# Operand storage for the last adaLN modulation rows, and its ordering across the end of the mixer phase

A Trainium2 kernel in raw Bass, reviewed for correctness before it was run.

## The reference

~~~python
import jax, jax.numpy as jnp
from jax import lax
import numpy as np
D_MODEL = 1024
BATCH = 1
SEQ = 2048
DEPTH = 1
D_MIX = D_MODEL
D_CONV = D_MIX // 2
D_REC = D_MIX - D_CONV
CONV_WIDTH = 31
REC_EXPAND = 128
REC_HEADS = D_REC // REC_EXPAND
REC_DK = REC_EXPAND
REC_DV = D_REC // REC_HEADS
CHUNK = 64
D_IN = 2 * D_CONV + 4 * D_REC
IN_SPLITS = (D_CONV, 2 * D_CONV, 2 * D_CONV + D_REC, 2 * D_CONV + 2 * D_REC, 2 * D_CONV + 3 * D_REC)
N_GROUPS = 4
EXPERTS_PER_GROUP = 8
N_EXPERTS = N_GROUPS * EXPERTS_PER_GROUP
TOP_K = 2
D_EXPERT = D_MODEL // 4
EXPERT_BLOCK = 128
EPS = 1e-6
kernel_name = "hybrid_conv_hgrn2_hmoe_adaln"
def rms_norm(x, gain):
    xf = x.astype(jnp.float32)
    y = xf * lax.rsqrt(jnp.mean(xf * xf, axis=-1, keepdims=True) + EPS)
    return (y * gain.astype(jnp.float32)).astype(x.dtype)
def layer_norm(x, gain, bias):
    xf = x.astype(jnp.float32)
    mu = jnp.mean(xf, axis=-1, keepdims=True)
    xc = xf - mu
    y = xc * lax.rsqrt(jnp.mean(xc * xc, axis=-1, keepdims=True) + EPS)
    return (y * gain.astype(jnp.float32) + bias.astype(jnp.float32)).astype(x.dtype)
def conv_module(val, gate, dw_kernel, dw_bias, ln_gain, ln_bias):
    u = val * jax.nn.sigmoid(gate)
    u = lax.conv_general_dilated(
        u, dw_kernel[:, None, :].astype(u.dtype), window_strides=(1,),
        padding=[(CONV_WIDTH - 1, 0)],
        dimension_numbers=('NWC', 'WIO', 'NWC'),
        feature_group_count=D_CONV) + dw_bias.astype(u.dtype)
    u = layer_norm(u, ln_gain, ln_bias)
    return jax.nn.silu(u)
def hgrn2(q, f_logit, i, g, lb, norm_gain):
    B, S, _ = q.shape
    N = S // CHUNK
    out_dtype = q.dtype
    f32 = jnp.float32
    qf = jax.nn.silu(q.astype(f32))
    forget = lb + (1.0 - lb) * jax.nn.sigmoid(f_logit.astype(f32))
    k = 1.0 - forget
    log_f = jnp.log(forget)
    def heads(t, d):
        return t.reshape(B, N, CHUNK, REC_HEADS, d).transpose(0, 3, 1, 2, 4)
    qh, kh, lfh = heads(qf, REC_DK), heads(k, REC_DK), heads(log_f, REC_DK)
    vh = heads(i.astype(f32), REC_DV)
    b = jnp.cumsum(lfh, axis=3)
    b_last = b[:, :, :, -1:, :]
    q_dec = qh * jnp.exp(b)
    k_inv = kh * jnp.exp(-b)
    scores = jnp.einsum('bhncd,bhnsd->bhncs', q_dec, k_inv)
    causal = jnp.tril(jnp.ones((CHUNK, CHUNK), dtype=bool))
    scores = jnp.where(causal, scores, 0.0)
    o_intra = jnp.einsum('bhncs,bhnse->bhnce', scores, vh)
    k_end = kh * jnp.exp(b_last - b)
    chunk_state = jnp.einsum('bhncd,bhnce->nbhde', k_end, vh)
    chunk_decay = jnp.exp(b_last[:, :, :, 0, :]).transpose(2, 0, 1, 3)
    def step(state, inp):
        d_state, a = inp
        return state * a[..., None] + d_state, state
    s0 = jnp.zeros((B, REC_HEADS, REC_DK, REC_DV), f32)
    _, s_prev = lax.scan(step, s0, (chunk_state, chunk_decay))
    o_inter = jnp.einsum('bhncd,nbhde->bhnce', q_dec, s_prev)
    o = rms_norm(o_intra + o_inter, norm_gain)
    o = o.transpose(0, 2, 3, 1, 4).reshape(B, S, D_REC)
    return (o * jax.nn.silu(g.astype(f32))).astype(out_dtype)
def hier_moe(h, w_rg, b_rg, w_re, b_re, w_gate, w_up, w_down):
    B, S, D = h.shape
    T = B * S
    dt = h.dtype
    ht = h.reshape(T, D)
    f32 = jnp.float32
    group_p = jax.nn.softmax((ht @ w_rg).astype(f32) + b_rg.astype(f32), axis=-1)
    g_prob, g_idx = lax.top_k(group_p, 1)
    e_logit = ((ht @ w_re).astype(f32) + b_re.astype(f32)).reshape(T, N_GROUPS, EXPERTS_PER_GROUP)
    e_logit = jnp.take_along_axis(e_logit, g_idx[:, :, None], axis=1)[:, 0]
    e_p = jax.nn.softmax(e_logit, axis=-1)
    e_prob, e_local = lax.top_k(e_p, TOP_K)
    e_prob = e_prob / jnp.sum(e_prob, axis=-1, keepdims=True)
    weights = (g_prob * e_prob).reshape(-1)
    expert_ids = (g_idx * EXPERTS_PER_GROUP + e_local).reshape(-1)
    A = T * TOP_K
    token_ids = jnp.arange(A) // TOP_K
    order = jnp.argsort(expert_ids)
    sorted_e = expert_ids[order]
    sorted_tok = token_ids[order]
    counts = jnp.bincount(expert_ids, length=N_EXPERTS)
    padded = (counts + EXPERT_BLOCK - 1) // EXPERT_BLOCK * EXPERT_BLOCK
    pad_end = jnp.cumsum(padded)
    pad_start = pad_end - padded
    start = jnp.cumsum(counts) - counts
    dest = pad_start[sorted_e] + (jnp.arange(A) - start[sorted_e])
    n_rows = -(-A // EXPERT_BLOCK) * EXPERT_BLOCK + N_EXPERTS * EXPERT_BLOCK
    n_blocks = n_rows // EXPERT_BLOCK
    x_pad = jnp.zeros((n_rows, D), dt).at[dest].set(ht[sorted_tok])
    block_start = jnp.arange(n_blocks) * EXPERT_BLOCK
    block_expert = jnp.minimum(jnp.sum(block_start[:, None] >= pad_end[None, :], axis=1), N_EXPERTS - 1)
    def expert_block(args):
        xb, e = args
        hb = jax.nn.silu(xb @ w_gate[e]) * (xb @ w_up[e])
        return hb @ w_down[e]
    y_pad = lax.map(expert_block, (x_pad.reshape(n_blocks, EXPERT_BLOCK, D), block_expert))
    y_sorted = y_pad.reshape(n_rows, D)[dest] * weights[order][:, None].astype(dt)
    out = jnp.zeros((T, D), dt).at[sorted_tok].add(y_sorted)
    return out.reshape(B, S, D)
def setup_inputs(seed: int = 0) -> dict:
    key = jax.random.key(seed)
    ks = jax.random.split(key, 24)
    nrm = jax.random.normal
    f32 = jnp.float32
    L, D = DEPTH, D_MODEL
    return {
        "x": nrm(ks[0], (BATCH, SEQ, D), f32),
        "c": nrm(ks[1], (BATCH, D), f32),
        "w_ada": nrm(ks[2], (L, D, 6 * D), f32) * (0.5 * D ** -0.5),
        "b_ada": nrm(ks[3], (L, 6 * D), f32) * 0.01,
        "g_pre_mix": 1.0 + 0.01 * nrm(ks[4], (L, D), f32),
        "g_post_mix": 1.0 + 0.01 * nrm(ks[5], (L, D), f32),
        "w_in": nrm(ks[6], (L, D, D_IN), f32) * D ** -0.5,
        "dw_kernel": nrm(ks[7], (L, CONV_WIDTH, D_CONV), f32) * CONV_WIDTH ** -0.5,
        "dw_bias": nrm(ks[8], (L, D_CONV), f32) * 0.01,
        "conv_ln_gain": 1.0 + 0.01 * nrm(ks[9], (L, D_CONV), f32),
        "conv_ln_bias": nrm(ks[10], (L, D_CONV), f32) * 0.01,
        "lb_logits": nrm(ks[11], (L + 1, D_REC), f32) * 0.1,
        "rec_norm_gain": 1.0 + 0.01 * nrm(ks[12], (L, REC_DV), f32),
        "w_out": nrm(ks[13], (L, D_MIX, D), f32) * D_MIX ** -0.5,
        "g_pre_ffn": 1.0 + 0.01 * nrm(ks[14], (L, D), f32),
        "g_post_ffn": 1.0 + 0.01 * nrm(ks[15], (L, D), f32),
        "w_router_group": nrm(ks[16], (L, D, N_GROUPS), f32) * D ** -0.5,
        "b_router_group": nrm(ks[17], (L, N_GROUPS), f32) * 0.01,
        "w_router_expert": nrm(ks[18], (L, D, N_EXPERTS), f32) * D ** -0.5,
        "b_router_expert": nrm(ks[19], (L, N_EXPERTS), f32) * 0.01,
        "w_gate": nrm(ks[20], (L, N_EXPERTS, D, D_EXPERT), f32) * D ** -0.5,
        "w_up": nrm(ks[21], (L, N_EXPERTS, D, D_EXPERT), f32) * D ** -0.5,
        "w_down": nrm(ks[22], (L, N_EXPERTS, D_EXPERT, D), f32) * D_EXPERT ** -0.5,
    }
def reference(x, c, w_ada, b_ada, g_pre_mix, g_post_mix, w_in, dw_kernel, dw_bias,
              conv_ln_gain, conv_ln_bias, lb_logits, rec_norm_gain, w_out, g_pre_ffn,
              g_post_ffn, w_router_group, b_router_group, w_router_expert, b_router_expert,
              w_gate, w_up, w_down):
    cond = jax.nn.silu(c)
    lb_table = jnp.cumsum(jax.nn.softmax(lb_logits.astype(jnp.float32), axis=0), axis=0)
    for l in range(DEPTH):
        mod = (cond @ w_ada[l] + b_ada[l])[:, None, :]
        sh1, sc1, gt1, sh2, sc2, gt2 = jnp.split(mod, 6, axis=-1)
        h = rms_norm(x, g_pre_mix[l]) * (1.0 + sc1) + sh1
        proj = h @ w_in[l]
        cv, cg, q, f, i, g = jnp.split(proj, IN_SPLITS, axis=-1)
        y_conv = conv_module(cv, cg, dw_kernel[l], dw_bias[l], conv_ln_gain[l], conv_ln_bias[l])
        y_rec = hgrn2(q, f, i, g, lb_table[l], rec_norm_gain[l])
        y = jnp.concatenate([y_conv, y_rec], axis=-1) @ w_out[l]
        x = x + gt1 * rms_norm(y, g_post_mix[l])
        h = rms_norm(x, g_pre_ffn[l]) * (1.0 + sc2) + sh2
        y = hier_moe(h, w_router_group[l], b_router_group[l], w_router_expert[l],
                     b_router_expert[l], w_gate[l], w_up[l], w_down[l])
        x = x + gt2 * rms_norm(y, g_post_ffn[l])
    return x
_drawn_inputs = setup_inputs
def setup_inputs(seed=0):
    import zlib
    import numpy as np
    out = dict(_drawn_inputs(seed))
    spreads = {}
    factors = {'g_post_mix': 3.306,
     'dw_bias': 2.996,
     'conv_ln_gain': 3.862,
     'conv_ln_bias': 3.623,
     'lb_logits': 3.434,
     'rec_norm_gain': 3.389,
     'g_post_ffn': 8.0,
     'b_router_expert': 2.958}
    for name, (base, spread) in spreads.items():
        noise = np.random.default_rng([zlib.crc32(name.encode()), seed]).standard_normal(out[name].shape)
        drawn = base * np.exp(spread * noise) if base else spread * noise
        out[name] = __import__('jax').numpy.asarray(drawn.astype(out[name].dtype))
    for name, factor in factors.items():
        out[name] = (out[name] * factor).astype(out[name].dtype)
    return out
~~~

## The kernel before

This version failed with a data race:

~~~text
RaceCondition: Single-core race (core 0)
WRITE(logits) without proper synchronization with prior op READ(logits) which is PE instruction #4383, but this WRITE is only synchronized with PE instructions through #4377.
Prior Instruction I-5367 :  PE Matmult out=[dt.float32@pS_set+16384:[[512, 32], [1, 512]]] in=[dt.float32@win_set+2560:[[6144, 128], [1, 512]], dt.float32@logits_set+448:[[576, 128], [1, 32]]] start_tensor_calc=False stop_tensor_calc=True tile_size=(128, 32) tile_position=(0, 32)  update:S[ada_used]++1
Current Instruction I-9331 : DVE TensorTensor wait:S[logit_ready]>=14 out=[dt.float32@logits_set+468:[[576, 128], [1, 36]]] in=[dt.float32@bank2_set:[[512, 128], [1, 36]], dt.float32@brow_set:[[36, 128], [1, 36]]] op=AluOpType.add  update:S[logit_saved]++1
~~~

Parts that the change does not touch are left out, as marked.

~~~python
import concourse.bass as bass
from concourse import mybir
from contextlib import ExitStack
F32 = mybir.dt.float32
F32R = mybir.dt.float32r
I32 = mybir.dt.int32
U32 = mybir.dt.uint32
BF16 = mybir.dt.bfloat16
ALU = mybir.AluOpType
ACT = mybir.ActivationFunctionType
AX = mybir.AxisListType
P = 128
D = 1024
KD = D // P
SEQ = 2048
DC = 512
NCH = DC // P
NH = 4
CW = 31
HALO = CW - 1
T = 512
NB = SEQ // T
NT = T // P
CH = 64
NTILES = SEQ // P
NG, NEG = 4, 8
NE = NG * NEG
FE = 256
NR = NG + NE
EPS = 1e-6
NBLK = 64
MINBLK = 2 * SEQ // P
WSLOTS = 3
TAB = NBLK + 2
VEC = {}
# ... lines 36 to 41 left out
NVEC = _at
def wait(eng, sem, value):
    if isinstance(value, int) and value <= 0:
        return
    eng.wait_ge(sem, value)
def wait_apart(eng, sem, value, passed):
# ... lines 48 to 60 left out
def mixer_phase(nc, ap, c):
    with ExitStack() as ctx:
        sb = lambda n, s, d=F32: ctx.enter_context(nc.sbuf_tensor(n, s, d))
        def sem(n):
            c.mixer_sems.append(ctx.enter_context(nc.semaphore(n)))
            return c.mixer_sems[-1]
        col = lambda n, k: c.cols[:, VEC[n][0] + k:VEC[n][0] + k + 1]
        def overlaid(name, shape):
            with nc.sbuf_tensor(name, shape, F32) as values:
                pass
            return values, sb(name + "_operand", shape, F32R)
        hT_high, hT, hT_rest = c.hT_high, c.hT, c.hT_rest
        NSLOT = 3
# ... lines 74 to 97 left out
        early = c.logits[:].rearrange("p t n -> p (t n)")
        cond = c.cols[:, VEC["c"][0]:VEC["c"][1]]
        mod, lbt = early[:, KD:7 * KD], early[:, 7 * KD:7 * KD + 4 * NCH].rearrange("p (a n) -> p a n", a=4)
        bank = [ctx.enter_context(nc.psum_tensor(f"bank{i}", [P, 512], F32)) for i in range(4)]
        pS = ctx.enter_context(nc.psum_tensor("pS", [P, 512], F32))
        pO = ctx.enter_context(nc.psum_tensor("pO", [P, 512], F32))
        bank += [pS, pO]
        pD = ctx.enter_context(nc.psum_tensor("pD", [P, 512], F32))
        pT = ctx.enter_context(nc.psum_tensor("pT", [P, 512], F32))
        vec_in, mask_step, turned, cols_ready, cond_ready = (
            sem(n) for n in ("vec_in", "mask_step", "turned", "cols_ready", "cond_ready"))
        lb_in = sem("lb_in")
        ada_in = [sem(f"ada_in{i}") for i in range(4)] + [sem(f"ada_late_in{i}") for i in range(3)]
        route_in, act_passed = sem("route_in"), sem("act_passed")
        ada_used, ada_cols_done, scale1_ready, mod_ready = (
            sem(n) for n in ("ada_used", "ada_cols_done", "scale1_ready", "mod_ready"))
        GROUP = P // 4
        cond_wide = early[:, 8 * NR:8 * NR + KD * GROUP].rearrange("p (k n) -> p k n", k=KD)
        EARLY_VECS, SPLIT_VEC = ("c", "b_ada", "g_pre_mix"), VEC["g_pre_mix"][1]
        ROW_ORDER = (0, 1, 2, 3, 6, 7, 8, 9, 4, 5, 10, 11)
        rows_done = lambda p: (ada_used, 4 * (ROW_ORDER.index(p) + 1))
        mod_step, diag_ready, row_done, bias_ready = (
            sem(n) for n in ("mod_step", "diag_ready", "row_done", "bias_ready"))
        x_in = [sem(f"x_in{i}") for i in range(NT)]
        x_landed = lambda t, i: (x_in[i], 16) if t == 0 else (x_in[i % 2], 16 + 32 * (t - 1) + 16 * (i // 2 + 1))
        win_in = [sem(f"win_in{i}") for i in range(NSLOT)]
        wo_in = sem("wo_in")
        res_in = [sem("res_in0"), sem("res_in1")]
        x_rstd, x_normed, xT_ready, hT_ready = sem("x_rstd"), sem("x_normed"), sem("xT_ready"), sem("hT_ready")
        hT_raw, hT_split, high_ready, rest_ready = (sem("hT_raw0"), sem("hT_raw1")), sem("hT_split"), sem("high_ready"), sem("rest_ready")
        proj_ready = sem("proj_ready")
        gate_sig, u_ready = sem("gate_sig"), sem("u_ready")
        q_parts, g_parts, v_ready = sem("q_parts"), sem("g_parts"), sem("v_ready")
# ... lines 131 to 147 left out
        CONV_STEPS, MASK_STEPS = NCH * CW + 2 * NCH, 12
# ... lines 149 to 151 left out
        NPIECE = 12
        GATE, Q, FG, VI, GG = DC, 2 * DC, 3 * DC, 4 * DC, 5 * DC
        PIECES = [((j * P, P), (GATE + j * P, P)) for j in range(NCH)]
        PIECES += [((Q + j * P, P), (FG + j * P, P)) for j in range(NH)]
        PIECES += [((VI + j * 256, 256),) for j in range(2)] + [((GG + j * 256, 256),) for j in range(2)]
        AU = 2 * NPIECE
        MODS, ADA_PIECES = 6, 12
        ada_slot = [wo[:, 0:4], wo[:, 4:8]] + [heads_buf[:, 2 * i:2 * i + 2].rearrange("p a (b n) -> p (a b) n", n=D) for i in range(2)]
        ada_slot.append(win[:, 0:2].rearrange("p a (b n) -> p (a b) n", n=D))
        slot_of = lambda p: p if p < 4 else 4 if p >= 10 else p % 2
        by_column = lambda p: (win[:, 0:2] if p == 10 else c.x1_early[:, 4:8] if p == 11 else heads_buf[:, 2 * p - 4:2 * p - 2]).rearrange(
            "p a (b n) -> p (a b) n", n=512)
        ADA_TURN = {6: 1, 7: 1, 8: 2, 9: 2, 4: 3, 5: 3, 10: 1, 11: 2}
# ... lines 165 to 167 left out
        def load_ada(eng, p):
            m, half = p // 2, p % 2
            if m in (1, 5):
                eng.dma_start(by_column(p), ap["w_ada"][0, :, m * D + half * 512:m * D + (half + 1) * 512]
                              .rearrange("(k p) n -> p k n", p=P)).then_inc(ada_load(p)[0], 16)
                return
            eng.dma_start(ada_slot[slot_of(p)], ap["w_ada"][0, half * 512:(half + 1) * 512, m * D:(m + 1) * D]
                          .rearrange("(k p) n -> p k n", p=P)).then_inc(ada_load(p)[0], 16)
# ... lines 176 to 186 left out
        def win_bytes(t, j):
            per_block = sum(16 * len(PIECES[i]) for i in range(NPIECE) if i % NSLOT == j % NSLOT)
            return t * per_block + sum(16 * len(PIECES[i]) for i in range(j + 1) if i % NSLOT == j % NSLOT)
        tile_no = lambda t, w: t * NT - 2 + w
        def present(kind, at, t):
            if kind in TILE_WORK:
                return at[0] >= (2 if t == 0 else 0) and (t < NB or at[0] < 2)
            if kind in NEXT_WORK:
                return t < NB - 1
            if kind in FIRST_WORK:
                return t == 0
            if kind in LAST_WORK:
                return t == NB
            return t < NB
        TILE_WORK = ("y", "r", "l", "ysum", "x1sum", "rin", "ynorm", "x1norm", "logit")
        NEXT_WORK = ("T", "piece", "xsum", "raw", "high", "split", "xnorm", "input", "rest")
        FIRST_WORK = ("ada", "gaterow", "columns", "rows", "bias", "mods", "gains", "row", "bcopy")
        LAST_WORK = ("late", "last", "group", "expert")
        def bank_of(unit, t):
            kind, i, half = unit
            if kind == "T":
                return 2 * (1 if i == 3 else i) + half if t < 0 else 2 + half
            return i % 4 if kind == "A" else 2 * (i % 2) + half
        place = lambda kind, i, half, t: bank[bank_of((kind, i, half), t)]
        def reader(unit, t):
            kind, i, half = unit
            if kind == "T":
                return hT_raw[half], (t + 1) * NT + i + 1
            if kind == "y":
                return y_normed, 2 * tile_no(t, i) + half + 1
            if kind == "r":
                return rin_ready, 2 * tile_no(t, i) + half + 1
            if kind == "l":
                return logit_saved, tile_no(t, i) + 1
            n = i
            if n < 8:
                return u_ready, t * NCH + n // 2 + 1
            if n < 16:
                return q_parts, (t * NH + (n - 8) // 2) * 3 + 2 + n % 2
            if n < 20:
                return v_ready, t * 4 + (n - 16) + 1
            return g_parts, t * 4 + (n - 20) + 1
        @block.sync
        def _(sp):
# ... lines 231 to 249 left out
            for j in range(2):
                load_piece(0, j)
            for t in range(NB):
                if t > 0:
                    for j in range(2):
# ... lines 255 to 257 left out
                for j in range(2, NPIECE):
                    load_piece(t, j)
            sp.wait_ge(proj_ready, NB * AU)
            load_ada(sp, 10)
            sp.wait_ge(ada_in[6], 16)
# ... lines 263 to 269 left out
        def _(pool):
            def load_residual(t, w):
                pool.dma_start(xres[:, w % 2], x_d[tile_no(t, w) * P:tile_no(t, w) * P + P, :]).then_inc(res_in[w % 2], 16)
            def clear_y(g):
                pool.dma_start(ap["y"][g * P:(g + 1) * P, :].rearrange("p (a n) -> p a n", n=64),
                               c.zeros[:].unsqueeze(1).to_broadcast([P, D // 64, 64])).then_inc(y_cleared, 16)
            def store(t, ws):
                if t < NB:
                    pool.wait_ge(proj_ready, (t + 1) * AU)
                else:
# ... lines 280 to 284 left out
                for w in ws:
# ... lines 286 to 290 left out
                    pool.dma_start(xn_d[rows, :], xres[:, w % 2]).then_inc(xn_stored[w % 2], 16)
                    if t < NB:
                        clear_y(g)
                        if t == NB - 1 and w < 3:
                            clear_y(NTILES - 2 + w)
                    if w + 2 in ws:
# ... lines 297 to 301 left out
            ch.step(nc.gpsimd.affine_select(out=c.ident[:], in_=c.ident[:], compare_op=ALU.not_equal, fill=1.0,
                                            base=0, pattern=[[-1, P]], channel_multiplier=1))
            ch.link(nc.gpsimd.memset(cond_wide[:, 0:KD], 0.0))
            ch.step(nc.gpsimd.memset(c.ones[:], 1.0))
            ch.step(nc.gpsimd.memset(c.causal[:], 1.0))
            ch.step(nc.gpsimd.memset(c.restart[:], 1.0))
            ch.step(nc.gpsimd.memset(c.epsc[:], EPS))
            ch.sync()
# ... lines 310 to 312 left out
            ch.step(nc.gpsimd.memset(c.causal[0:CH, CH:P], 0.0))
            ch.step(nc.gpsimd.memset(c.restart[:].rearrange("p (n k) -> p n k", k=CH)[:, :, 0:1], 0.0))
            ch.step(nc.gpsimd.memset(c.zeros[:], 0.0))
            ch.step(nc.gpsimd.iota(c.first8[:], [[1, NEG]], base=0, channel_multiplier=0, allow_small_or_imprecise_dtypes=True))
# ... lines 317 to 329 left out
            pool.dma_start(wo[:], ap["w_out"][0].rearrange("(k p) n -> p k n", p=P)).then_inc(wo_in, 16)
            for t in range(NB + 1):
                store(t, [w for w in range(NT) if present("y", (w,), t)])
            for s in x1_stored + xn_stored:
                pool.wait_ge(s, NB * 32)
            pool.wait_ge(y_cleared, (NTILES + 1) * 16)
        @block.tensor
        def _(pe):
            taken = {4: (cols_ready, 2), 5: (cols_ready, 2)}
            def take(kind, i, half, t):
# ... lines 340 to 342 left out
                taken[n] = reader((kind, i, half), t)
                return bank[n]
            def turn_in(t, i):
                pe.wait_ge(x_normed, t * NT + i + 1)
# ... lines 347 to 352 left out
            def ada_row(outs, p):
                pe.wait_ge(*ada_load(p))
                half = p % 2
                for r in range(2):
                    for k in range(4):
                        last = nc.tensor.matmul(outs[r][k * GROUP:(k + 1) * GROUP, :], cond_wide[:, 4 * half + k, :],
                                                ada_slot[slot_of(p)][:, k, r * 512:(r + 1) * 512], start=half == 0,
                                                stop=half == 1, skip_group_check=True)
                        if r == 1:
                            last.then_inc(ada_used, 1)
            def ada_row_part(out, p):
                pe.wait_ge(*ada_load(p))
                for k in range(KD):
                    last = nc.tensor.matmul(out[k % 4 * GROUP:(k % 4 + 1) * GROUP, :], cond_wide[:, k, :], by_column(p)[:, k, :],
                                            start=k < 4, stop=k >= 4, skip_group_check=True)
                    if k >= 4:
                        last.then_inc(ada_used, 1)
            def late_rows():
                ada_row((pS, pO), 6)
                ada_row((pS, pO), 7)
            def ada_columns(m):
                if m != 1:
                    pe.wait_ge(row_saved, {0: 2, 3: 6, 4: 8, 2: 10, 5: 12}[m])
                out = {1: pD[:, 0:KD], 4: bank[1][:, 0:KD], 2: bank[0][:, 0:KD], 5: pS[:, 0:KD]}.get(m, pT[:, m * KD:(m + 1) * KD])
                for j in range(KD):
                    if m == 1 and j % 4 == 0:
                        pe.wait_ge(row_saved, 3 + j // 4)
                    last = nc.tensor.matmul(out[:, j:j + 1], ada_acc[m][:, j * P:(j + 1) * P], c.ones[:, 0:1],
                                            start=True, stop=True, skip_group_check=True)
                last.then_inc(ada_cols_done, 1)
            def ada_half(half):
                if half == 0:
                    for n in range(2):
                        pe.wait_ge(*taken[n])
                ada_row(bank[0:2], 8 + half)
            def gate_half(half):
                if half == 0:
                    pe.wait_ge(row_saved, 8)
                ada_row(bank[0:2], 4 + half)
            def late_half(half):
                pe.wait_ge(*((masked, NB * NT), (o_saved, NB * NT))[half])
                ada_row_part((pS, pO)[half], 10 + half)
            def middle_columns():
                ada_columns(4)
                ada_columns(2)
            def piece_half(t, n):
                j, half = n // 2, n % 2
                high, rest = piece_view(win_high[:, j % NSLOT]), piece_view(win_rest[:, j % NSLOT])
                pe.wait_ge(rest_ready, t * NPIECE + j + 1)
                if n == 0:
                    pe.wait_ge(hT_ready, (t + 1) * NT)
                out = take("A", n, 0, t)
                if j < 8:
                    cols = slice(half * P, (half + 1) * P)
# ... lines 407 to 419 left out
            def first_quarter(n, s):
                pe.wait_ge(rest_ready, 1)
                pe.wait_ge(hT_ready, 2 * s + 2)
                out = take("A", n, 0, 0) if s == 0 else place("A", n, 0, 0)
                high, rest = piece_view(win_high[:, 0]), piece_view(win_rest[:, 0])
                cols, tok = slice(n * P, (n + 1) * P), slice(s * 256, (s + 1) * 256)
# ... lines 426 to 474 left out
            def scores(t, i):
                tok = slice(i * P, (i + 1) * P)
                if i == 0:
                    pe.wait_ge(exp_used, (t + 1) * 3 * NH)
                    pe.wait_ge(centred, (t + 1) * NCH)
                    if t == 0:
                        pe.wait_ge(mod_ready, 1)
                    wait(pe, yT_rec, t * NT)
                else:
# ... lines 484 to 552 left out
            FIRST = [("mean",), ("ada", 0), ("ada", 1), ("T", 0), ("var",), ("gaterow", 0), ("A", 0), ("gaterow", 1), ("T", 1), ("B", 0), ("O", 0), ("T", 2),
# ... lines 554 to 557 left out
            MIDDLE = [("y", 0, 0), ("T", 0), ("mean",), ("T", 1), ("y", 0, 1), ("T", 2), ("var",), ("T", 3), ("y", 1, 0),
# ... lines 559 to 562 left out
            FINAL = [("y", 0, 0), ("mean",), ("y", 0, 1), ("var",), ("y", 1, 0), ("y", 1, 1), ("A", 0), ("B", 0), ("O", 0),
# ... lines 564 to 566 left out
            TAIL = [("late", 0), ("late", 1), ("y", 0, 0), ("y", 0, 1), ("y", 1, 0), ("y", 1, 1), ("last",), ("r", 0), ("l", 0), ("r", 1), ("l", 1)]
# ... lines 568 to 616 left out
        def _(act):
            A = nc.scalar.activation
# ... lines 619 to 694 left out
            def save_row(rows, p, columns, parts=(0, 1)):
                act.wait_ge(*rows_done(p))
                wait(act, ada_cols_done, columns)
                for r in parts:
                    A(ada_acc[p // 2][:, r * 512:(r + 1) * 512], rows[r][:], ACT.Copy).then_inc(row_saved, 1)
# ... lines 700 to 713 left out
            def y_sums(t, w):
                g = tile_no(t, w)
                ch = Chain(act, a_out, 7 * g)
                if w < 2:
                    act.wait_ge(proj_ready, min(t + 1, NB) * AU)
                s = sums[:, 8 + 2 * (w % 2):10 + 2 * (w % 2)]
                r = sums[:, 12 + w % 2:13 + w % 2]
# ... lines 721 to 741 left out
            def router_in(t, w):
                g = tile_no(t, w)
                act.wait_ge(x1_stored[w % 2], t * 32 + 16 * (w // 2))
                for half in range(2):
                    act.wait_ge(rT_ready, 2 * g + half + 1)
                    A(yt[:, w % 2, half * 512:(half + 1) * 512], place("r", w, half, t)[:], ACT.Copy).then_inc(rin_ready, 1)
            def squares(t, k):
                act.wait_ge(centred, t * NCH + k + 1)
# ... lines 750 to 780 left out
            FIRST = [("ln", 0), ("ln", 1), ("ln", 2), ("end", 0), ("exps", 0), ("xsum", 0), ("ln", 3), ("sq", 0), ("exps", 1),
# ... lines 782 to 788 left out
            MIDDLE = [("ln", 0), ("xsum", 0), ("xsum", 1), ("ln", 1), ("ln", 2), ("raw", 0), ("end", 0), ("exps", 0), ("xsum", 2),
# ... lines 790 to 796 left out
            FINAL = [("ln", 0), ("ln", 1), ("ln", 2), ("end", 0), ("exps", 0), ("sq", 0), ("sq", 1), ("sq", 2), ("sq", 3),
# ... lines 798 to 802 left out
            TAIL = [("late", 0), ("late", 1), ("ysum", 0), ("x1sum", 0), ("ysum", 1), ("rin", 0), ("x1sum", 1), ("rin", 1)]
# ... lines 804 to 822 left out
            A(cond_wide[:, 0:KD, 0:1], cond.unsqueeze(2), ACT.Silu)
            A(cond, cond, ACT.Silu).then_inc(cond_ready, 1)
            logs()
            x_sums(0, 0)
# ... lines 827 to 834 left out
            split_piece(0, 0)
            act.wait_ge(scale1_ready, 1)
            for i in range(NT):
                raw_input(0, i)
# ... lines 839 to 845 left out
        def _(dve):
            V = nc.vector
# ... lines 848 to 927 left out
            def scan(t, h):
                dve.wait_ge(logf_ready, t * NH + h + 1)
                V.tensor_tensor_scan(ki[:, h], c.restart[:], ki[:, h], 0.0, ALU.mult, ALU.add).then_inc(b_ready, 1)
            def to_end(t, h):
                n = t * NH + h
# ... lines 933 to 964 left out
            def save_logits(t, w):
                g = tile_no(t, w)
                dve.wait_ge(logit_ready, g + 1)
                V.tensor_tensor(c.logits[:, g, :],
                                place("l", w, 0, t)[:, 0:NR], c.brow[:], ALU.add).then_inc(logit_saved, 1)
            def centre(t):
                dve.wait_ge(mean_ready, t + 1)
# ... lines 972 to 983 left out
            def mask(t, i):
                dve.wait_ge(score_ready, t * NT + i + 1)
                V.copy_predicated(c.scoreT[:, i % 2].rearrange("p (h n) -> p h n", h=NH),
                                  c.causal[:].bitcast(I32).unsqueeze(1).to_broadcast([P, NH, P]),
                                  pS[:].rearrange("p (h n) -> p h n", h=NH)).then_inc(masked, 1)
            def next_state(t, i, s):
# ... lines 990 to 999 left out
            def save_outputs(t, i):
                dve.wait_ge(o_ready, 2 * (t * NT + i + 1))
                if i >= 2:
                    dve.wait_ge(oT_psum, t * NT + i - 1)
                elif t < NB - 1:
                    dve.wait_ge(x_rstd, (t + 2) * NT)
                else:
# ... lines 1007 to 1019 left out
            FIRST = [("scan", 0), ("scan", 1), ("diff", 0), ("centre",), ("head", 0), ("diff", 1), ("xnorm", 0), ("scan", 2),
# ... lines 1021 to 1023 left out
                     ("state", 1, 0), ("mods",), ("state", 1, 1), ("osave", 1), ("gateo", 0), ("raw", 3), ("oms", 1),
                     ("mask", 2), ("state", 2, 0), ("gateo", 1), ("place", 0), ("gains",), ("rest", 0), ("input", 0),
                     ("input", 1), ("osave", 2), ("place", 1), ("state", 2, 1), ("input", 2), ("ynorm", 2),
                     ("x1norm", 2), ("bcopy",), ("place", 2), ("oms", 2), ("place", 3), ("mask", 3), ("state", 3, 0),
                     ("input", 3), ("ynorm", 3), ("logit", 2), ("state", 3, 1), ("x1norm", 3), ("osave", 3),
                     ("gateo", 2), ("oms", 3), ("gateo", 3), ("rest", 1), ("logit", 3)]
            MIDDLE = [("xnorm", 0), ("scan", 0), ("xnorm", 1), ("diff", 0), ("raw", 0), ("centre",), ("xnorm", 2), ("raw", 1),
                     ("head", 0), ("scan", 1), ("diff", 1), ("xnorm", 3), ("raw", 2), ("scan", 2), ("head", 1),
                     ("diff", 2), ("raw", 3), ("scan", 3), ("head", 2), ("diff", 3), ("scale",), ("head", 3),
                     ("ynorm", 0), ("mask", 0), ("state", 0, 0), ("place", 0), ("x1norm", 0), ("state", 0, 1),
                     ("ynorm", 1), ("mask", 1), ("osave", 0), ("state", 1, 0), ("oms", 0), ("gateo", 0),
                     ("state", 1, 1), ("logit", 0), ("osave", 1), ("x1norm", 1), ("mask", 2), ("state", 2, 0),
                     ("input", 0), ("place", 1), ("oms", 1), ("input", 1), ("gateo", 1), ("input", 2), ("logit", 1),
                     ("state", 2, 1), ("ynorm", 2), ("osave", 2), ("rest", 0), ("x1norm", 2), ("mask", 3), ("oms", 2),
                     ("input", 3), ("gateo", 2), ("place", 2), ("state", 3, 0), ("ynorm", 3), ("osave", 3),
                     ("logit", 2), ("x1norm", 3), ("oms", 3), ("state", 3, 1), ("gateo", 3), ("logit", 3),
                     ("place", 3), ("rest", 1)]
            FINAL = [("scan", 0), ("diff", 0), ("centre",), ("head", 0), ("scan", 1), ("diff", 1), ("scan", 2),
                     ("head", 1), ("diff", 2), ("scan", 3), ("head", 2), ("diff", 3), ("scale",), ("head", 3),
                     ("ynorm", 0), ("mask", 0), ("state", 0, 0), ("place", 0), ("x1norm", 0), ("state", 0, 1),
                     ("ynorm", 1), ("mask", 1), ("osave", 0), ("state", 1, 0), ("oms", 0), ("gateo", 0),
                     ("state", 1, 1), ("logit", 0), ("osave", 1), ("x1norm", 1), ("mask", 2), ("state", 2, 0),
                     ("place", 1), ("oms", 1), ("gateo", 1), ("logit", 1), ("state", 2, 1), ("ynorm", 2), ("osave", 2),
                     ("x1norm", 2), ("mask", 3), ("oms", 2), ("gateo", 2), ("place", 2), ("state", 3, 0), ("ynorm", 3),
                     ("osave", 3), ("logit", 2), ("x1norm", 3), ("oms", 3), ("state", 3, 1), ("gateo", 3),
                     ("logit", 3), ("place", 3)]
            TAIL = [("group",), ("ynorm", 0), ("x1norm", 0), ("expert",), ("ynorm", 1), ("x1norm", 1), ("last",), ("logit", 0), ("logit", 1)]
            def steps(t):
                for kind, *at in FIRST if t == 0 else TAIL if t == NB else FINAL if t == NB - 1 else MIDDLE:
                    if not present(kind, at, t):
                        continue
                    if kind in NEXT_WORK:
                        {"xnorm": norm_in, "raw": modulate, "input": rest_of_input, "rest": rest_of_piece}[kind](t + 1, *at)
                    elif kind in FIRST_WORK:
                        {"mods": modulation, "gains": gains,
                         "bcopy": bias_to_rows}[kind](*at)
                    elif kind in LAST_WORK:
                        {"last": last_gain, "group": first_groups, "expert": first_experts}[kind](*at)
                    else:
                        {"scan": scan, "diff": to_end, "head": decayed, "centre": centre, "scale": scale_conv, "mask": mask,
                         "state": next_state, "osave": save_outputs, "oms": output_squares, "gateo": gate_outputs, "place": place_conv,
                         "ynorm": y_norm, "x1norm": x1_norm, "logit": save_logits}[kind](t, *at)
            cols = lambda n: c.cols[:, VEC[n][0]:VEC[n][1]]
            m_of = lambda i: mod[:, i * KD:(i + 1) * KD]
            b_ada_of = lambda i: c.cols[:, VEC["b_ada"][0] + i * KD:VEC["b_ada"][0] + (i + 1) * KD]
            def modulation():
                dve.wait_ge(ada_cols_done, 5)
                for m, columns in ((4, bank[1]), (2, bank[0])):
                    mod_chain.step(V.tensor_tensor(m_of(m), columns[:, 0:KD], b_ada_of(m), ALU.add))
                mod_chain.sync()
                mod_chain.step(V.scalar_tensor_tensor(out=c.scale2[:], in0=m_of(4), scalar=1.0, in1=cols("g_pre_ffn"),
                                                      op0=ALU.add, op1=ALU.mult))
                mod_chain.step(V.tensor_copy(c.shift2[:], m_of(3)))
                mod_chain.link(V.tensor_tensor(c.gcol[:, 0:KD], m_of(2), cols("g_post_mix"), ALU.mult))
                for r in range(2):
                    for j in range(4):
# ... lines 1080 to 1082 left out
            def gains():
                for r in range(2):
                    dve.wait_ge(row_done, r + 1)
                    mod_chain.step(V.tensor_copy(c.grow[:, r * 512:(r + 1) * 512], bank[r][:]))
                dve.wait_ge(row_done, 3)
                V.tensor_tensor(c.brow[0:1, :], c.brow[0:1, :], bank[2][0:1, 0:NR], ALU.add).then_inc(bias_ready, 1)
                for k in range(KD):
                    mod_chain.step(V.tensor_scalar(c.wroute[:, k, :], c.wroute[:, k, :], c.scale2[:, k:k + 1], None, ALU.mult))
                mod_chain.sync()
                dve.sem_inc(mod_ready, 1)
            def bias_to_rows():
                dve.wait_ge(row_done, 4)
                mod_chain.link(V.tensor_copy(c.brow[:], bank[3][:, 0:NR]))
                dve.sem_inc(mod_ready, 1)
            def first_groups():
                dve.wait_ge(ln_normed, NB * NCH)
                dve.wait_ge(logit_saved, NTILES - 2)
                choose_group(nc, c, mod_chain.link, EARLY)
            def first_experts():
                choose_expert(nc, c, mod_chain.link, EARLY)
            def last_gain():
                dve.wait_ge(ada_cols_done, MODS)
                mod_chain.link(V.tensor_tensor(c.gcol[:, KD:2 * KD], pS[:, 0:KD], b_ada_of(5), ALU.add))
                mod_chain.link(V.tensor_tensor(c.gcol[:, KD:2 * KD], c.gcol[:, KD:2 * KD], cols("g_post_ffn"), ALU.mult))
            ch = mod_chain = Chain(dve, mod_step)
            ch.step(V.memset(c.state[:], 0.0))
            ch.step(V.memset(c.scoreT[:], 0.0))
# ... lines 1110 to 1114 left out
            def save_columns(m):
                dve.wait_ge(ada_cols_done, m + 1)
                ch.link(V.tensor_tensor(m_of(m), (pT, pD)[m][:, 0:KD], b_ada_of(m), ALU.add))
            save_columns(0)
# ... lines 1119 to 1136 left out
            save_columns(1)
            mod_chain.step(V.scalar_tensor_tensor(out=c.scale1[:], in0=m_of(1), scalar=1.0, in1=cols("g_pre_mix"),
                                                  op0=ALU.add, op1=ALU.mult))
            mod_chain.link(V.tensor_copy(c.shift1[:], m_of(0)))
            dve.sem_inc(scale1_ready, 1)
            modulate(0, 0)
            modulate(0, 1)
# ... lines 1144 to 1149 left out
            rest_of_piece(0, 1)
            for t in range(NB):
                conv(t)
                if t == 0:
                    dve.wait_ge(ada_cols_done, 3)
                    mod_chain.link(V.tensor_tensor(m_of(3), pT[:, 3 * KD:4 * KD], b_ada_of(3), ALU.add))
                    dve.sem_inc(mod_ready, 1)
                steps(t)
            steps(NB)
def choose_group(nc, c, link, rows):
    V, n = nc.vector, rows.stop - rows.start
    group, expert = c.logits[:, rows, 0:NG], c.logits[:, rows, NG:NR].rearrange("p t (g e) -> p t g e", g=NG)
    by_group = c.by_group[:, rows]
    first_max(nc, c, link, group, c.t16[0], c.g4[0], c.g4[1], c.g4[2], rows, NG)
    link(V.tensor_tensor(by_group.rearrange("p t (g e) -> p t g e", g=NG), expert,
                         c.g4[2][:, rows].unsqueeze(3).to_broadcast([P, n, NG, NEG]), ALU.mult))
    link(V.tensor_reduce(c.e8[0][:, rows], by_group.rearrange("p t (g e) -> p t e g", g=NG), axis=AX.X, op=ALU.add))
    first_max(nc, c, link, c.e8[0][:, rows], c.t16[2], c.e8[1], c.e8[5], c.e8[2], rows, NEG)
def choose_expert(nc, c, link, rows):
# ... lines 1169 to 1172 left out
    link(V.tensor_tensor(c.hot[:].rearrange("p (g e) t -> p g e t", g=NG)[:, :, :, rows],
                         c.g4[2][:, rows].rearrange("p t g -> p g t").unsqueeze(2).to_broadcast([P, NG, NEG, n]),
                         c.e8[4][:, rows].rearrange("p t e -> p e t").unsqueeze(1).to_broadcast([P, NG, NEG, n]), ALU.mult))
def first_max(nc, c, link, values, best, diff, cand, onehot, rows, n):
    V, tiles = nc.vector, rows.stop - rows.start
    best, index, diff, cand, onehot = best[:, rows], c.t16[1][:, rows], diff[:, rows], cand[:, rows], onehot[:, rows]
    wide = lambda a: a.unsqueeze(2).to_broadcast([P, tiles, n])
    link(V.tensor_reduce(best, values, axis=AX.X, op=ALU.max))
    link(V.tensor_tensor(diff, values, wide(best), ALU.subtract))
# ... lines 1182 to 1185 left out
EARLY_ROWS = 8
EARLY, LATE = slice(0, NTILES - 2), slice(NTILES - 2, NTILES)
def routing_stage(nc, ap, c):
    with ExitStack() as ctx:
        sb = lambda n, s, d=F32: ctx.enter_context(nc.sbuf_tensor(n, s, d))
        sem = c.sem
        psum = lambda n: ctx.enter_context(nc.psum_tensor(n, [P, 512], F32))
        NA = 2 * NTILES
        GROUP, NEAR = 8, 20
# ... lines 1195 to 1229 left out
    def route_gpsimd(pool):
        io = lambda out, n, first=0, by=0: nc.gpsimd.iota(out, [[1, n]], base=first, channel_multiplier=by, allow_small_or_imprecise_dtypes=True)
        nc.gpsimd.memset(restart[:], 1.0).then_inc(fill_done, 1)
        nc.gpsimd.memset(behindf[:], 0.0).then_inc(fill_done, 1)
        pool.wait_ge(fill_done, 2)
# ... lines 1235 to 1249 left out
    def route_scalar(act):
        A = nc.scalar.activation
# ... lines 1252 to 1262 left out
        for r in range(2):
            act.wait_ge(gain_psum, r + 1)
            A(c.grow2[:, r * 512:(r + 1) * 512], pg[r][:], ACT.Copy)
        def place(q):
            part = slice(GROUP * q, GROUP * q + GROUP)
            act.wait_ge(equal_ready, q + 1)
# ... lines 1269 to 1309 left out
    def route_vector(dve):
        V = nc.vector
        L = Chain(dve, dve_step).link
# ... lines 1313 to 1426 left out
def expert_stage(nc, ap, c):
# ... lines 1428 to 1430 left out
    QK = 2
    NQ = KD // QK
    xg = c.xg
    x_high = sb("x_high", [P, KD, P], F32R)
    with nc.sbuf_tensor("x_raw", [P, KD, P], F32) as x_raw:
        pass
    x_rest = sb("x_rest", [P, KD, P], F32R)
    with nc.sbuf_tensor("scaled", [P, 3 * D + 3 * P], F32) as c.scaled:
# ... lines 1439 to 1463 left out
    def expert_sync(sp):
# ... lines 1465 to 1495 left out
        ROUNDS = NTILES // 2
# ... lines 1497 to 1611 left out
    def expert_scalar(act):
        A = nc.scalar.activation
# ... lines 1614 to 1680 left out
    def expert_vector(dve):
        V = nc.vector
# ... lines 1683 to 1743 left out
def combine_stage(nc, ap, c, out):
    sem = c.sem
    ON_PE = (0, 1, 4, 7, 10)
    GROUPS = [(0,), (1,)] + [(i, i + 1) for i in range(2, NTILES, 2)]
# ... lines 1748 to 1761 left out
    STORE_ORDER = [2, 3, 0, 5, 1, 6, 8, 4, 9, 11, 12, 7, 13, 14, 10, 15]
    SAVE_AFTER = {0: 5, 1: 7, 4: 9, 7: 11, 10: 15}
# ... lines 1764 to 1779 left out
    def combine_scalar(act):
        A = nc.scalar.activation
# ... lines 1782 to 1787 left out
        for g, group in enumerate(GROUPS):
            part = slice(group[0], group[-1] + 1)
            for i in group:
                act.wait_ge(y_in[i], 16)
                A(junk[i - group[0]], y_tile(i), ACT.Square, accum_out=ss[:, i:i + 1]).then_inc(squared, 1)
            act.wait_ge(squared, group[-1] + 1)
            A(rstd[:, part], ss[:, part], ACT.Ln, bias=c.epsc[:], scale=1.0 / D).then_inc(logged, 1)
            act.wait_ge(logged, g + 1)
# ... lines 1796 to 1829 left out
    def combine_vector(dve):
        V = nc.vector
# ... lines 1832 to 1850 left out
INPUTS = ["x", "c", "w_ada", "b_ada", "g_pre_mix", "g_post_mix", "w_in", "dw_kernel", "dw_bias",
# ... lines 1852 to 1855 left out
def build(nc, ap, out):
    c = Kept()
    c.mixer_sems = []
    with ExitStack() as ctx:
        sb = lambda n, s, d=F32: ctx.enter_context(nc.sbuf_tensor(n, s, d))
# ... lines 1861 to 1867 left out
        c.pool_passed, c.sp_passed = (ctx.enter_context(nc.semaphore(n)) for n in ("pool_passed", "sp_passed"))
        ap["x1"] = nc.dram_tensor("x1_dram", (SEQ, D), F32, kind=DEBUG_KIND).ap()
        ap["xn"] = nc.dram_tensor("xn_dram", (SEQ, D), F32, kind=DEBUG_KIND).ap()
        ap["y"] = nc.dram_tensor("y_dram", (SEQ + P, D), F32, kind="Internal").ap()
        ap["weight"] = nc.dram_tensor("weight_dram", (2 * SEQ, 1), F32, kind="Internal").ap()
        with ExitStack() as chosen:
            kb = lambda n, s, d=F32: chosen.enter_context(nc.sbuf_tensor(n, s, d))
# ... lines 1875 to 1881 left out
        with ExitStack() as projected:
            c.hT_high = projected.enter_context(nc.sbuf_tensor("hT_high", [P, KD, T], F32R))
            with nc.sbuf_tensor("hT", [P, KD, T], F32) as c.hT:
                pass
            c.hT_rest = projected.enter_context(nc.sbuf_tensor("hT_operand", [P, KD, T], F32R))
        c.x1_early = sb("x1_early", [P, EARLY_ROWS, D])
        c.x1_in = ctx.enter_context(nc.semaphore("x1_in"))
        with ExitStack() as mix:
            mb = lambda n, s, d=F32: mix.enter_context(nc.sbuf_tensor(n, s, d))
# ... lines 1891 to 1901 left out
        c.sem = lambda n: ctx.enter_context(nc.semaphore(n))
        c.routed = c.sem("routed")
        with ExitStack() as moe:
            eb = lambda n, s, d=F32: moe.enter_context(nc.sbuf_tensor(n, s, d))
# ... lines 1906 to 1919 left out
            c.kept_psum = lambda n: moe.enter_context(nc.psum_tensor(n, [P, 512], F32))
# ... lines 1921 to 1947 left out
DEBUG_KIND = "Internal"
def kernel(**inputs):
# ... lines 1950 to 1954 left out
    for name in INPUTS:
        a = np.ascontiguousarray(inputs[name])
        arrays[f"{name}_in"] = a
        ap[name] = nc.dram_tensor(f"{name}_in", a.shape, mybir.dt.from_np(a.dtype), kind="ExternalInput").ap()
    out = nc.dram_tensor("out", (1, SEQ, D), F32, kind="ExternalOutput").ap()
# ... lines 1960 to 1963 left out
~~~

## The change

The modulation pieces 10 and 11 are multiplied after the last token block, when the logits buffer that holds `cond_wide` has already received router logits. The change gives those two pieces their own stationary operand, `late_cond_wide`, laid over the first 256 columns of `c.restart`, which the recurrence scan no longer needs by then. The vector engine clears that area at the end of the last block, copies the activated condition into column 0 of each group and raises `cond_again`. The tensor engine waits for it before both late halves.

~~~diff
--- before.py
+++ after.py
@@ -108,14 +108,15 @@
             sem(n) for n in ("vec_in", "mask_step", "turned", "cols_ready", "cond_ready"))
         lb_in = sem("lb_in")
         ada_in = [sem(f"ada_in{i}") for i in range(4)] + [sem(f"ada_late_in{i}") for i in range(3)]
         route_in, act_passed = sem("route_in"), sem("act_passed")
-        ada_used, ada_cols_done, scale1_ready, mod_ready = (
-            sem(n) for n in ("ada_used", "ada_cols_done", "scale1_ready", "mod_ready"))
+        ada_used, cond_again, ada_cols_done, scale1_ready, mod_ready = (
+            sem(n) for n in ("ada_used", "cond_again", "ada_cols_done", "scale1_ready", "mod_ready"))
         GROUP = P // 4
         cond_wide = early[:, 8 * NR:8 * NR + KD * GROUP].rearrange("p (k n) -> p k n", k=KD)
         EARLY_VECS, SPLIT_VEC = ("c", "b_ada", "g_pre_mix"), VEC["g_pre_mix"][1]
         ROW_ORDER = (0, 1, 2, 3, 6, 7, 8, 9, 4, 5, 10, 11)
+        late_cond_wide = c.restart[:, 0:KD * GROUP].rearrange("p (k n) -> p k n", k=KD)
         rows_done = lambda p: (ada_used, 4 * (ROW_ORDER.index(p) + 1))
         mod_step, diag_ready, row_done, bias_ready = (
             sem(n) for n in ("mod_step", "diag_ready", "row_done", "bias_ready"))
         x_in = [sem(f"x_in{i}") for i in range(NT)]
@@ -195,14 +196,14 @@
                 return t < NB - 1
             if kind in FIRST_WORK:
                 return t == 0
             if kind in LAST_WORK:
-                return t == NB
+                return t == NB - (kind == "cond")
             return t < NB
         TILE_WORK = ("y", "r", "l", "ysum", "x1sum", "rin", "ynorm", "x1norm", "logit")
         NEXT_WORK = ("T", "piece", "xsum", "raw", "high", "split", "xnorm", "input", "rest")
         FIRST_WORK = ("ada", "gaterow", "columns", "rows", "bias", "mods", "gains", "row", "bcopy")
-        LAST_WORK = ("late", "last", "group", "expert")
+        LAST_WORK = ("cond", "late", "last", "group", "expert")
         def bank_of(unit, t):
             kind, i, half = unit
             if kind == "T":
                 return 2 * (1 if i == 3 else i) + half if t < 0 else 2 + half
@@ -362,9 +363,9 @@
                             last.then_inc(ada_used, 1)
             def ada_row_part(out, p):
                 pe.wait_ge(*ada_load(p))
                 for k in range(KD):
-                    last = nc.tensor.matmul(out[k % 4 * GROUP:(k % 4 + 1) * GROUP, :], cond_wide[:, k, :], by_column(p)[:, k, :],
+                    last = nc.tensor.matmul(out[k % 4 * GROUP:(k % 4 + 1) * GROUP, :], (late_cond_wide if p >= 10 else cond_wide)[:, k, :], by_column(p)[:, k, :],
                                             start=k < 4, stop=k >= 4, skip_group_check=True)
                     if k >= 4:
                         last.then_inc(ada_used, 1)
             def late_rows():
@@ -390,8 +391,9 @@
                     pe.wait_ge(row_saved, 8)
                 ada_row(bank[0:2], 4 + half)
             def late_half(half):
                 pe.wait_ge(*((masked, NB * NT), (o_saved, NB * NT))[half])
+                pe.wait_ge(cond_again, 1)
                 ada_row_part((pS, pO)[half], 10 + half)
             def middle_columns():
                 ada_columns(4)
                 ada_columns(2)
@@ -1045,9 +1047,9 @@
                      ("state", 1, 1), ("logit", 0), ("osave", 1), ("x1norm", 1), ("mask", 2), ("state", 2, 0),
                      ("place", 1), ("oms", 1), ("gateo", 1), ("logit", 1), ("state", 2, 1), ("ynorm", 2), ("osave", 2),
                      ("x1norm", 2), ("mask", 3), ("oms", 2), ("gateo", 2), ("place", 2), ("state", 3, 0), ("ynorm", 3),
                      ("osave", 3), ("logit", 2), ("x1norm", 3), ("oms", 3), ("state", 3, 1), ("gateo", 3),
-                     ("logit", 3), ("place", 3)]
+                     ("logit", 3), ("place", 3), ("cond",)]
             TAIL = [("group",), ("ynorm", 0), ("x1norm", 0), ("expert",), ("ynorm", 1), ("x1norm", 1), ("last",), ("logit", 0), ("logit", 1)]
             def steps(t):
                 for kind, *at in FIRST if t == 0 else TAIL if t == NB else FINAL if t == NB - 1 else MIDDLE:
                     if not present(kind, at, t):
@@ -1057,9 +1059,9 @@
                     elif kind in FIRST_WORK:
                         {"mods": modulation, "gains": gains,
                          "bcopy": bias_to_rows}[kind](*at)
                     elif kind in LAST_WORK:
-                        {"last": last_gain, "group": first_groups, "expert": first_experts}[kind](*at)
+                        {"cond": spread_cond, "last": last_gain, "group": first_groups, "expert": first_experts}[kind](*at)
                     else:
                         {"scan": scan, "diff": to_end, "head": decayed, "centre": centre, "scale": scale_conv, "mask": mask,
                          "state": next_state, "osave": save_outputs, "oms": output_squares, "gateo": gate_outputs, "place": place_conv,
                          "ynorm": y_norm, "x1norm": x1_norm, "logit": save_logits}[kind](t, *at)
@@ -1093,8 +1095,11 @@
             def bias_to_rows():
                 dve.wait_ge(row_done, 4)
                 mod_chain.link(V.tensor_copy(c.brow[:], bank[3][:, 0:NR]))
                 dve.sem_inc(mod_ready, 1)
+            def spread_cond():
+                mod_chain.link(V.memset(late_cond_wide, 0.0))
+                V.tensor_copy(late_cond_wide[:, :, 0:1], cond.unsqueeze(2)).then_inc(cond_again, 1)
             def first_groups():
                 dve.wait_ge(ln_normed, NB * NCH)
                 dve.wait_ge(logit_saved, NTILES - 2)
                 choose_group(nc, c, mod_chain.link, EARLY)
~~~

## The check

The check is the build for the chip, then a run in the instruction-level simulator with its race detector on. The run must end, and the outputs must be finite and agree with the reference within bounds. The ways it can end:

A. it passes
B. a data race: two accesses to the same memory (SBUF, PSUM or DRAM) that nothing orders, a PSUM bank conflict among them
C. a semaphore race: a wait that different increments can meet, or an increment or clear that is not ordered with a wait and can change what the wait sees
D. deadlock or hang: instructions wait on each other for ever, whether the build finds the cycle, the simulator stops, or the run times out
E. NaN or inf turns up in an output or on the way
F. wrong values: finite, but they differ from the reference by more than the check allows
G. a read of memory that was never written or still holds another tile's data, or an access out of bounds
H. the build refuses the kernel: no space, an operand or instruction that the hardware rules do not allow, or a check of the builder such as low-precision accumulation
I. the chip stops the program with an error

## The review, before the run

**The old conflict.** `c.logits` has 16 × 36 = 576 columns, and `cond_wide` occupies 288 to 543, which are tiles 8 to 15. The late matmul with k=5 read 448 to 479, while tile 13 is written at 468 to 503. Tiles 8 to 12 had been overwritten before that, so a wait alone would have left wrong values. The operand had to be rebuilt, and the change rebuilds it. The only `cond_wide` readers left are pieces 0 to 9, which finish in the setup and block 0. Tile 8 is first written in block 2 (`tile_no(2, 2)` = 8), behind `logit_ready`, so those accesses are ordered.

**Lifetime of `c.restart`.** `scan` passes it whole beside `ki[:, h]`, so it should be 512 wide and 8 × 32 = 256 columns fit. Its last visible reader is `("scan", 3)` in FINAL. TAIL has no scan, and `("cond",)` closes FINAL. The scan increments `b_ready`, and the decay work that consumes it lies between the scan and the memset on the same engine.

**Clear, copy, read.** `mod_chain.link(V.memset(late_cond_wide, 0.0))` steps the chain and waits, so the copy into column 0 cannot overtake the clear. The Trainium skill's "VectorE: DVE Perf Modes" says that same-engine order alone does not make a read after a write safe; this pair is two writes, and the link orders them too. The copy carries `then_inc(cond_again, 1)`, and both late halves wait for 1. The semaphore has one increment and one threshold.

**Source value.** `cond` lies in `c.cols`, not in the logits. `A(cond, cond, ACT.Silu)` leaves silu(c) there at the start. DVE has since waited on many later ACT increments (`logf_ready`), so the read is ordered. `last_gain` still reads `c.cols` in TAIL, so the tensor is alive.

**Dispatch.** `present("cond", (), 3)` tests `t == NB - 1` and does not touch `at[0]`. The dictionary in `steps` has the key, and `spread_cond` is defined before `steps` is called. The PE and ACT lists need no entry.

**Deadlock.** In the old report DVE was ordered with PE through #4377, and k=5 was #4383, so k=0 was #4378. The router matmul for tile 13 therefore comes just before the late rows. DVE's `("logit", 3)` needs nothing from TAIL. `("place", 3)` prepares data for TAIL's output projection and should need only FINAL work. No cycle appears.

**Counts.** Piece 10 takes `ada_used` to 44 and piece 11 to 48, matching `rows_done`. Row saves reach 12 for m=5. `ada_cols_done` reaches 6 in the order 0, 1, 3, 4, 2, 5.

**PSUM.** `pS` waits for the last `masked` and `pO` for the last `o_saved`. k and k+4 share one 32-partition group, with start on k<4. The skill's "PSUM — Partial Sum Buffer" gives the clearing region as bank × quadrant, so the four groups do not disturb each other. `ada_columns(5)` reuses `pS` only after both rows are saved.

**Shapes and dtype.** Both sides of the copy are [128, 8, 1]. The moving operand is fp32, and `c.restart` is presumably fp32 like its neighbours. The memset fills all 256 columns, so PE reads nothing unwritten.

**Least trust.** The doubtful place is `c.restart` after the mixer. Its allocation and the handover to the next stage are not shown, and a later buffer may occupy the same bytes. Pool's `memset(restart[:], 1.0)` in routing comes after Pool has waited for the final `x1_stored`. Those stores follow the TAIL `y` matmuls, which PE issues after both late halves. ACT and DVE also leave through TAIL. Only an early SP load into that space could conflict, and none is visible. The late tail itself (`by_column(11)` in `c.x1_early`, `ada_acc[5]`) ran little or not at all in the previous version. The `lbt` overlay in tile 1 also relies on hidden code.

Chances: A 0.68, B 0.12, C 0.03, D 0.04, E 0.01, F 0.07, G 0.02, H 0.03, I 0.00.

Forecast: A.

## The result

The version passed the check. It also gave the right result on a Trainium2 chip.

## Why

The earlier run decides which conflict had to go. Its report names a PE read at `logits_set+448`, 32 columns wide. `cond_wide` starts at 8 × 36 = 288 and each k takes 32 columns, so this is k=5. The moving operand at `win_set+2560` = 5 × 512 and the output at `pS_set+16384` = partition 32 agree with k=5 of piece 10. The write at 468 is tile 13 = 13 × 36, and 468 to 479 is common to both. That write waits for `logit_ready` 14, which covers PE only through #4377.

**Why a wait alone would not do.** `late_half(0)` waits for `masked` to reach `NB * NT` = 16, the last mask of FINAL. In the DVE list `("logit", 0)` and `("logit", 1)` of that block, tiles 10 and 11, stand before `("mask", 3)`. Tiles 8 to 11 fill columns 288 to 431, so k=0 to k=3 and the first half of k=4 would have read logits in place of the condition. The change removes both troubles by giving `late_half` an operand outside `c.logits`.

**The new storage.** `late_cond_wide` is the first 8 × 32 = 256 columns of `c.restart`. In the lines shown, the last reader of its old contents is `scan`. The last block's scans stand early in FINAL, `("cond",)` ends FINAL, and TAIL has no scan. Had `("cond",)` stood before `("scan", 3)`, that scan would have used zeros and condition values as its restart mask in the first 256 columns; not run.

**The clear.** `c.restart` held 1.0 except at the start of every 64 columns. Each matmul uses all 32 columns, and `ada_columns` later multiplies the saved rows by `c.ones`, which sums over all 128 partitions. Only column 0 of each group may be nonzero. Without `V.memset(late_cond_wide, 0.0)` the other columns would add sums of `w_ada` into the m=5 modulation, finite but wrong; not run. The memset goes through `mod_chain.link`, so the copy into column 0 comes after it.

**The hand-over.** The copy ends in `.then_inc(cond_again, 1)`, and `late_half` has `pe.wait_ge(cond_again, 1)` ahead of both pieces. One increment serves both waits, as no line shown lowers the semaphore between them.

**The dispatch.** `present` returns `t == NB - (kind == "cond")`, which is 3 for `cond`. With a plain `t == NB`, `steps` would have skipped the entry in FINAL. No increment of `cond_again` would then exist and PE would wait for ever at its first TAIL step; not run.

**No cycle.** The holder is DVE's `spread_cond`, at the end of FINAL. The waiter is PE's first TAIL step, after PE's own FINAL steps. Before `spread_cond`, DVE waits for `logit_ready` 14, which the report shows met by PE through #4377, ahead of the late matmuls. The waits of `place_conv` are left out, but the run ended.

**Counts.** Ten pieces give `ada_used` 40, then 44 and 48, as `rows_done` asks for pieces 10 and 11.

The run does not settle what each precaution contributes, since none was left out. The allocation of `c.restart`, what takes its bytes after the mixer, and the loads into `c.x1_early` rest on the pass alone.

## On a chip

A simulator pass leaves open how close engines come in real time; the Trainium skill's "VectorE: DVE Perf Modes" reports stale same-engine reads on trn2 when no semaphore stands between the write and the read. Here a Trainium2 run gave the right result too. That one result does not prove every timing safe, but the code puts `mod_chain.link` and `cond_again` at the two hand-overs.

## The review in hindsight

The forecast was right. The deciding step was that the operand "had to be rebuilt", joined with the lifetime of `c.restart`: its last visible reader is in FINAL and `("cond",)` comes after it.

Two steps were given without their full working. "Tiles 8 to 12 had been overwritten before that" follows from the waits in `late_half` for tiles 8 to 11. `("logit", 2)`, tile 12, stands after both `("mask", 3)` and `("osave", 3)` in FINAL, so the two waits in `late_half` do not cover it. The report names the write of tile 13 and not the earlier write of tile 12, which overlaps k=5 at 448 to 467; this suggests that another wait, in code not shown, orders tile 12. The conclusion does not depend on tile 12. "#4378" for k=0 fits the report: the router work of tile 13, through #4377, comes before k=0 in PE's order, and the six matmuls k=0 to k=5 just fill #4378 to #4383. The no-cycle argument needs #4377 to precede k=0.

The review checked that the memset leaves nothing unwritten, but not why the zeros matter: `ada_columns` sums over all partitions, so the old ones in `c.restart` would have spoiled the values. Its least-trusted place, the bytes of `c.restart` after the mixer, caused no failure.

## What to carry to other kernels

When a race report names an overlay, work out its columns and list every write to them before the late reader; if the data is already overwritten and the reader cannot be put ahead of those writes, it needs another place or a rebuild, not only a wait. For the new place, find the last reader of the old contents, the first write and the first reader of the new, and what orders each after the one before. Check that whatever the old contents leave in the padding is cleared when a later step sums over it, and that the dispatch table really emits the producer in the trip where the waiter expects it.
